# A change to a kernel

A Trainium2 kernel in Tile. Each change is traced through the code before it is run; then its result is given, and at the end why.

## The inputs

From the reference program:

~~~python
D_MODEL = 1024
BATCH = 1
SEQ = 1024
DEPTH = 2
GRID_W = 64
CTX_LEN = 256
N_MIXERS = 2
N_Q_HEADS = 16
N_KV_HEADS = 4
HEAD_DIM = 128
ATTN_WIDTH = N_Q_HEADS * HEAD_DIM
KV_WIDTH = N_KV_HEADS * HEAD_DIM
ATTN_PROJ = 2 * ATTN_WIDTH + 2 * KV_WIDTH
WINDOW = 128
BLOCK = 128
ROPE_BASE = 10000.0
CONV_WIDTH = 2 * D_MODEL
CONV_PROJ = 3 * CONV_WIDTH
CONV_K = 31
EPS = 1e-6
kernel_name = "hybrid_swa_sink_conformer_prefix_dit"
_drawn_inputs = setup_inputs
def setup_inputs(seed: int = 0) -> dict:
    key = jax.random.key(seed)
    ks = jax.random.split(key, 20)
    n_attn = (DEPTH + N_MIXERS - 1) // N_MIXERS
    n_conv = DEPTH // N_MIXERS
    nrm = jax.random.normal
    f32 = jnp.float32
    return {
        "x": nrm(ks[0], (BATCH, SEQ, D_MODEL), f32),
        "c": nrm(ks[1], (BATCH, D_MODEL), f32),
        "ctx": nrm(ks[2], (BATCH, CTX_LEN, D_MODEL), f32),
        "c_ctx": nrm(ks[3], (D_MODEL,), f32),
        "ada_w": nrm(ks[4], (DEPTH, D_MODEL, 3 * D_MODEL), f32) * D_MODEL ** -0.5,
        "ada_b": nrm(ks[5], (DEPTH, 3 * D_MODEL), f32) * 0.01,
        "norm_g": 1.0 + 0.01 * nrm(ks[6], (DEPTH, D_MODEL), f32),
        "attn_w_in": nrm(ks[7], (n_attn, D_MODEL, ATTN_PROJ), f32) * D_MODEL ** -0.5,
        "attn_sink": nrm(ks[8], (n_attn, N_Q_HEADS), f32) * 0.5,
        "attn_w_out": nrm(ks[9], (n_attn, ATTN_WIDTH, D_MODEL), f32) * ATTN_WIDTH ** -0.5,
        "conv_w_in": nrm(ks[10], (n_conv, D_MODEL, CONV_PROJ), f32) * D_MODEL ** -0.5,
        "conv_b_in": nrm(ks[11], (n_conv, CONV_PROJ), f32) * 0.01,
        "conv_dw_w": nrm(ks[12], (n_conv, CONV_K, CONV_WIDTH), f32) * CONV_K ** -0.5,
        "conv_dw_b": nrm(ks[13], (n_conv, CONV_WIDTH), f32) * 0.01,
        "conv_ln_g": 1.0 + 0.01 * nrm(ks[14], (n_conv, CONV_WIDTH), f32),
        "conv_ln_b": nrm(ks[15], (n_conv, CONV_WIDTH), f32) * 0.01,
        "conv_w_out": nrm(ks[16], (n_conv, CONV_WIDTH, D_MODEL), f32) * CONV_WIDTH ** -0.5,
        "final_g": 1.0 + 0.01 * nrm(ks[17], (D_MODEL,), f32),
    }
def setup_inputs(seed=0):
    import zlib
    import numpy as np
    out = dict(_drawn_inputs(seed))
    spreads = {}
    factors = {'ada_b': 5.506,
     'norm_g': 8.0,
     'attn_sink': 8.0,
     'conv_b_in': 54.106,
     'conv_dw_b': 64.0,
     'conv_ln_g': 64.0,
     'conv_ln_b': 64.0,
     'final_g': 31.974}
    for name, (base, spread) in spreads.items():
        noise = np.random.default_rng([zlib.crc32(name.encode()), seed]).standard_normal(out[name].shape)
        drawn = base * np.exp(spread * noise) if base else spread * noise
        out[name] = __import__('jax').numpy.asarray(drawn.astype(out[name].dtype))
    for name, factor in factors.items():
        out[name] = (out[name] * factor).astype(out[name].dtype)
    return out
~~~

## The kernel

This version passes the check below. Parts that the changes do not touch are left out, as marked.

~~~python
from contextlib import ExitStack
from collections import deque
import numpy as np
import concourse.bass as bass
import concourse.tile as tile
from concourse import mybir
from concourse._compat import with_exitstack
F32 = mybir.dt.float32
F32R = mybir.dt.float32r
AF = mybir.ActivationFunctionType
ALU = mybir.AluOpType
P = 128
D = 1024
T = 1024
CT = 256
KT = D // P
NH = 16
NG = 4
HD = 128
AW = NH * HD
KW = NG * HD
CW = 2 * D
NJ = CW // P
TAPS = 31
EPS = 1e-6
SCALE = HD ** -0.5
NEG = -1.0e30
TB = T // P
ADA_FP = ((0, 0), (0, 1), (0, 2), (0, 3), (1, 0), (1, 1), (2, 0), (2, 1))
ADA_G = ()
FILL = (12, 15, 11, 12)
DEFER = 6
EARLY = 2
FIRST = 5
EARLY_ROWS = 7
EARLY_FROM = 1
KEEP = 8
BYBLOCK = 3
ZV = (1, 4, 7)
P_COST = 1.5
D_COST = 0.75
JSPLIT = 15
ZFROM = 8
EA = 2
LOWS = 5
LATE_FROM = 7
LN_AT = (1, 6, 7)
LN1_AT = ((0, 2), (1, 0), (1, 1))
class Pages:
    def __init__(self, pool, n, tag, words):
        self.pool, self.tag, self.words = pool, tag, words
        self.free_ = deque(range(n))
        self.at = {}
        self.count = 0
    def alloc(self, dt, shape=None, name="pg"):
        if not self.free_:
            raise RuntimeError(str([t[1].name for t in self.at.values()]))
        i = self.free_.popleft()
        self.count += 1
        t = self.pool.tile([P] + list(shape or [self.words]), dt, tag=f"{self.tag}{i}",
                           name=f"{name}_{self.tag}_{self.count}", bufs=1)
        self.at[id(t)] = (i, t)
        return t
    def free(self, *ts):
        for t in ts:
            i, _ = self.at.pop(id(t))
            self.free_.append(i)
class InOrder:
    def __init__(self, tc, eng):
        self.tc, self.eng, self.on = tc, eng, False
    def __getattr__(self, name):
        f = getattr(self.eng, name)
        def call(*a, **k):
            r = f(*a, **k)
            return self.tc.keep_in_program_order(r) if self.on else r
        return call
@with_exitstack
def backbone_kernel(
    ctx_stack: ExitStack,
    tc: tile.TileContext,
    x, c, ctx, c_ctx, ada_w, ada_b, norm_g, attn_w_in, attn_sink, attn_w_out,
    conv_w_in, conv_b_in, conv_dw_w, conv_dw_b, conv_ln_g, conv_ln_b, conv_w_out, final_g,
    k_cos, k_sin, k_mask, k_ident, k_sel,
    out,
):
    nc = tc.nc
    V, A, G, PE, SY = (InOrder(tc, e) for e in (nc.vector, nc.scalar, nc.gpsimd, nc.tensor, nc.sync))
    def pin(which):
        for k, e in zip("VAGPS", (V, A, G, PE, SY)):
            e.on = k in which
    PSUM = bass.MemoryType.PSUM
    cpool = ctx_stack.enter_context(tc.tile_pool(name="cpool", bufs=1))
    pgpool = ctx_stack.enter_context(tc.tile_pool(name="pages", bufs=1))
    ps = ctx_stack.enter_context(tc.tile_pool(name="ps", bufs=2, space=PSUM))
    dr = ctx_stack.enter_context(tc.tile_pool(name="dr", bufs=1, space=bass.MemoryType.DRAM))
    pg = Pages(pgpool, 45, "page", 1024)
    hp = Pages(pgpool, 6, "half", 528)
    uid = [0]
    def nm(s):
        uid[0] += 1
        return f"{s}_{uid[0]}"
    def ps_s():
        return ps.tile([P, 1024], F32, tag="s", name=nm("pss"), bufs=2)
    oflip = [0]
    def ps_o(i=None):
        if i is None:
            oflip[0] ^= 1
            i = oflip[0]
        return ps.tile([P, 512], F32, tag=f"o{i}", name=nm("pso"), bufs=1)
    def ps_g():
        return ps.tile([P, 512], F32, tag="g", name=nm("psg"), bufs=2)
    flip = [0]
    def ps_og():
        flip[0] ^= 1
        return ps_o() if flip[0] else ps_g()
    def ctile(shape, dt, name):
        return cpool.tile(shape, dt, tag=name, name=name, bufs=1)
    def small(shape, dt=F32, name="sm", bufs=2):
        return cpool.tile(shape, dt, tag=f"{name}", name=nm(name), bufs=bufs)
    def act(out, in_, func, **kw):
        return A.activation(out=out, in_=in_, func=func, **kw)
    def tt(eng, out, a, b, op):
        return eng.tensor_tensor(out=out, in0=a, in1=b, op=op)
    def stt(out, in0, scalar, in1, op0, op1):
        return V.scalar_tensor_tensor(out=out, in0=in0, scalar=scalar, in1=in1, op0=op0, op1=op1)
    def split_lo(eng, lo, full, hi):
        return tt(eng, lo, full, hi.bitcast(F32), ALU.subtract)
    ident = ctile([P, P], F32, "ident")
# ... lines 129 to 138 left out
    SY.dma_start(out=crow[0:8], in_=c.rearrange("o (r p) -> (o r) p", p=P))
    SY.dma_start(out=crow[8:16], in_=c_ctx.rearrange("(r p) -> r p", p=P))
# ... lines 141 to 143 left out
    G.memset(ones, 1.0)
    def rstd_of(ssum, n, width, between=lambda: None):
        ms = small([P, width], name=f"ms{width}")
        V.tensor_scalar(out=ms, in0=ssum, scalar1=1.0 / n, scalar2=EPS, op0=ALU.mult, op1=ALU.add)
# ... lines 148 to 154 left out
        tt(V, q, q, ms, ALU.mult)
        V.tensor_scalar(out=q, in0=q, scalar1=-0.5, scalar2=1.5, op0=ALU.mult, op1=ALU.add)
        r2 = small([P, width], name=f"r2{width}")
        tt(V, r2, r, q, ALU.mult)
        return r2
    def mm3(o, wh, wl, rh, rl, start, stop):
        PE.matmul(o, wh, rh, start=start, stop=False)
        PE.matmul(o, wh, rl, start=False, stop=False)
        PE.matmul(o, wl, rh, start=False, stop=stop)
    behind = []
    class WStream:
        def __init__(self, srcs, nraw=2, lo_eng=None, hp=False):
            self.hp = hp
            self.srcs = srcs
            self.raw, self.hl = {}, {}
            self.nl = self.ns = 0
            self.nraw = nraw
            self.lo_eng = lo_eng or (lambda i: V)
        def load(self):
            if self.nl >= len(self.srcs) or self.nl - self.ns >= self.nraw:
                return
            i = self.nl
            r = pg.alloc(F32, [KT, P], "wraw")
            SY.dma_start(out=r, in_=self.srcs[i].rearrange("(k p) n -> p k n", p=P))
            self.raw[i] = r
            self.nl += 1
        def split(self, low=None):
            if self.ns >= self.nl:
                return
            i = self.ns
            r = self.raw.pop(i)
            h, l = pg.alloc(F32R, [KT, P], "whi"), pg.alloc(F32R, [KT, P], "wlo")
            if self.hp:
                with tc.high_priority():
                    act(h, r, AF.Copy)
                    split_lo(self.lo_eng(i), l, r, h)
            else:
                ins = act(h, r, AF.Copy)
                if behind:
                    after(ins, anchor_exp)
                    after(split_lo(self.lo_eng(i), l, r, h), anchor_rec)
                elif low is not None:
                    low.append(lambda: (split_lo(self.lo_eng(i), l, r, h), pg.free(r)))
                else:
                    split_lo(self.lo_eng(i), l, r, h)
            if low is None or behind:
                pg.free(r)
            self.hl[i] = (h, l)
            self.ns += 1
        def need(self, i):
            while self.ns <= i:
                self.load()
                self.split()
            return self.hl[i]
        def done(self, i):
            pg.free(*self.hl.pop(i))
    W = attn_w_in[0]
    def wcol(c0):
        return W[:, c0:c0 + P]
    wk = [wcol(AW + g * P) for g in range(NG)]
    wv = [wcol(AW + KW + g * P) for g in range(NG)]
    chunks = []
    cidx = {}
    def add_chunk(key, src):
        cidx[key] = len(chunks)
        chunks.append(src)
    for key, src in (("k", 0), wk[0]), (("q", 0), wcol(0)), (("v", 0), wv[0]):
        add_chunk(key, src)
    for h in range(NH):
        zq = [(("z", h), wcol(AW + 2 * KW + h * P))]
        if h + 1 < NH:
            zq.insert(1 if h < 4 or h % 4 == 3 else 0, (("q", h + 1), wcol((h + 1) * P)))
        for key, src in zq:
            add_chunk(key, src)
        if h % 4 == 3 and h + 1 < NH:
            add_chunk(("k", h // 4 + 1), wk[h // 4 + 1])
            add_chunk(("v", h // 4 + 1), wv[h // 4 + 1])
    wsA = WStream(chunks, nraw=4, lo_eng=lambda i: V if i else G)
    NPR = KT // 2
    R = {}
    araw = {}
    def ada_load(pr, pages=range(4)):
        if pr not in R:
            R[pr] = hp.alloc(F32, None, "arow")
            araw[pr] = [pg.alloc(F32, [2, 2, 256], "araw") for _ in range(4)]
        for i in pages:
            for j in range(2):
                SY.dma_start(out=araw[pr][i][:, :, j],
                             in_=ada_w[0, i * 256:i * 256 + 256, j * D + pr * 256:j * D + pr * 256 + 256]
                             .rearrange("(k p) n -> p k n", p=P))
        for j in range(2 if 3 in pages else 0):
            SY.dma_start(out=R[pr][4:5, j * 256:j * 256 + 256], in_=ada_b[0:1, j * D + pr * 256:j * D + pr * 256 + 256])
    def load_rows(src, n):
        ts = [pg.alloc(F32, [1024], "x") for _ in range(n)]
        for i in range(n):
            SY.dma_start(out=ts[i], in_=src[i * P:(i + 1) * P, :])
        return ts
# ... lines 252 to 271 left out
    def idle(n):
        o = gb
        for _ in range(n):
            PE.matmul(o, zr[:, 0:P], zr, start=True, stop=True)
# ... lines 276 to 292 left out
    def sumsq(tok, acc):
        junk = pg.alloc(F32, [1024], "junk")
        act(junk, tok, AF.Square, accum_out=acc)
        pg.free(junk)
    squares = {}
    def square(ts, which):
        n = len(ts)
        if id(ts) not in squares:
            squares[id(ts)] = small([P, n], name=f"ssx{n}", bufs=2)
        for i in which:
            sumsq(ts[i], squares[id(ts)][:, i:i + 1])
    def normalise(ts, engs, between=lambda: None):
        r = rstd_of(squares.pop(id(ts)), D, len(ts), between)
        for i in range(len(ts)):
            if engs[i] is A:
                act(ts[i], ts[i], AF.Copy, scale=r[:, i:i + 1])
            else:
                engs[i].tensor_scalar(out=ts[i], in0=ts[i], scalar1=r[:, i:i + 1], scalar2=1.0, op0=ALU.mult, op1=ALU.mult)
# ... lines 311 to 315 left out
    V.tensor_copy(cf[:, :, 0:2], csv)
    def modulated(psrc, dsts, s, b, n, lo_eng):
        f = pg.alloc(F32, [1024], "hf")
        V.tensor_scalar(out=f[:, 0:n], in0=psrc, scalar1=s, scalar2=b, op0=ALU.mult, op1=ALU.add)
        for dh, dl, view in dsts:
            act(dh, view(f), AF.Copy)
            split_lo(lo_eng, dl, view(f), dh)
        pg.free(f)
    def ada_split(pr, pages=range(4)):
        for i in pages:
            if (pr, i) not in ADA_FP:
                eng = G if (pr, i) in ADA_G else V
                raw = araw[pr][i]
                rv = raw.rearrange("p a b c -> p a (b c)")
                h, l = pg.alloc(F32R, [2, 512], "ahi"), pg.alloc(F32R, [2, 512], "alo")
                act(h, rv, AF.Copy)
                split_lo(eng, l, rv, h)
                pg.free(raw)
                araw[pr][i] = (h, l)
    ada_o, ada_n = {}, {}
    def ada_mm(pr, pages=range(4)):
        if pr not in ada_o:
            ada_o[pr], ada_n[pr] = ps_o(0), 0
# ... lines 339 to 367 left out
    def turn(ts, kt, bank):
        tp = bank()
        for i in range(len(ts)):
            PE.transpose(tp[:, i * P:(i + 1) * P], ts[i][:, kt * P:(kt + 1) * P], ident)
        return tp
    def x_tiles(*todo):
        fs = []
        for tp, kt, half, eng in todo:
# ... lines 376 to 383 left out
        for f, (tp, kt, half, eng) in zip(fs, todo):
# ... lines 385 to 387 left out
    def x_tile(tp, kt, half, eng):
        if half == 0:
            Hh.append(pg.alloc(F32R, [1024], "hh"))
            Hl.append(pg.alloc(F32R, [1024], "hl"))
        sl = slice(half * 512, half * 512 + 512)
        m, i = mods[kt // 2], kt % 2
        with tc.high_priority():
            modulated(tp, [(Hh[kt][:, sl], Hl[kt][:, sl], lambda f: f[:, 0:512])], m[:, 2 + i, 0:1], m[:, i, 0:1], 512, eng)
# ... lines 396 to 411 left out
    def x_mm(kt, half, acc, which):
        sl = slice(half * 512, half * 512 + 512)
        for n in which:
            w = wsA.hl[n]
            mm3(acc[n], w[0][:, kt], w[1][:, kt], Hh[kt][:, sl], Hl[kt][:, sl], kt == 0, kt == KT - 1)
    def rope_start(o, sl, pool=hp, q=A):
        qe, qs, m = (pool.alloc(F32, None, "rope") for _ in range(3))
        e, w, r = qe[:, 0:512], qs[:, 0:512], m[:, 0:512]
        act(e, o, AF.Copy)
        q.dma_start(out=w[0:64], in_=e[64:128])
        q.dma_start(out=w[64:128], in_=e[0:64])
        tt(V, r, o, cos[:, sl], ALU.mult)
        return pool, (qe, qs, m), w, r
    def rope_end(started, sl, dh, dl, eng, rest=G):
        pool, pgs, w, r = started
        tt(rest, w, w, sin[:, sl], ALU.mult)
        tt(eng, r, r, w, ALU.add)
        act(dh, r, AF.Copy)
        split_lo(rest, dl, r, dh)
        pool.free(*pgs)
    def rope(o, sl, dh, dl, eng):
        rope_end(rope_start(o, sl), sl, dh, dl, eng)
    acc0 = [sa[:, 0:512], sa[:, 512:1024], ga]
# ... lines 435 to 437 left out
    low = []
# ... lines 439 to 496 left out
    SY.dma_start(out=cos, in_=k_cos)
    SY.dma_start(out=sin, in_=k_sin)
# ... lines 499 to 524 left out
    lo, hi = slice(0, 512), slice(512, 1024)
# ... lines 526 to 529 left out
    def vt_split(vf, n, dh, dl):
        tp = ps_o()
        for i in range(n // P):
            PE.transpose(tp[:, i * P:(i + 1) * P], vf[:, i * P:(i + 1) * P], ident)
        t3 = tp[:, 0:n].rearrange("p (a b) -> p a b", b=P)
        act(dh, t3, AF.Copy)
        split_lo(V, dl, t3, dh)
# ... lines 537 to 540 left out
    V.tensor_scalar(out=nsink, in0=sink, scalar1=-1.0, scalar2=None, op0=ALU.mult)
    ozd = dr.tile([NH, P, T], F32, tag="ozd", name="ozd")
    vpgs = []
    def load_vecs():
        vecs_pg = hp.alloc(F32, None, "vecs")
        vecs = vecs_pg[:, 0:P]
        SY.dma_start(out=vecs[0:48], in_=conv_b_in.rearrange("o (r p) -> (o r) p", p=P))
        SY.dma_start(out=vecs[48:64], in_=conv_dw_b.rearrange("o (r p) -> (o r) p", p=P))
        SY.dma_start(out=vecs[64:80], in_=conv_ln_g.rearrange("o (r p) -> (o r) p", p=P))
        SY.dma_start(out=vecs[80:96], in_=conv_ln_b.rearrange("o (r p) -> (o r) p", p=P))
        ab_pg = hp.alloc(F32, None, "adab")
        abrow = ab_pg[:, 0:P]
        SY.dma_start(out=abrow[0:8], in_=ada_b[0:1, 2048:3072].rearrange("o (r p) -> (o r) p", p=P))
        SY.dma_start(out=abrow[8:32], in_=ada_b[1:2, :].rearrange("o (r p) -> (o r) p", p=P))
        vpgs[:] = [vecs_pg, ab_pg]
    def turn_vecs():
        vecs, abrow = (t[:, 0:P] for t in vpgs)
        tp = ps_o()
        PE.transpose(tp[:, 0:96], vecs[0:96], ident[0:96, 0:96])
        V.tensor_copy(vt[:, 0:96], tp[:, 0:96])
        tp = ps_o()
        PE.transpose(tp[:, 0:32], abrow[0:32], ident[0:32, 0:32])
        V.tensor_copy(abt, tp[:, 0:32])
        hp.free(*vpgs)
# ... lines 565 to 567 left out
    gd = [dr.tile([1, D], F32, tag=f"gd{i}", name=f"gd{i}") for i in range(2)]
    mod1 = ctile([P, 16], F32, "mod1")
    acc_a = mask_pg[:, 768:1024]
    ada_raw = [cpool.tile([P, n], F32, tag=t, name=t + "_raw", bufs=1)[:, 0:256]
               for t, n in (("dww", NJ * TAPS), ("wsum", NJ * 16))]
    anchor = []
    anchor_scale = []
    anchor_exp, anchor_rec = [], []
    def after(ins, anchor=anchor):
        if anchor:
            tc.add_manual_dep(ins.ins, anchor[0].ins.name, mybir.DependencyInfo(
                mybir.DependencyClass.NoSync, mybir.DependencyReason.DATA), reason="behind the softmax")
    def ada_rest():
        todo = [(l, c0) for l, c0 in [(0, 2048 + 256 * i) for i in range(4)] + [(1, 256 * i) for i in range(12)]]
        todo = [(l, c0, kt) for l, c0 in todo for kt in range(KT)]
        def load(i):
            l, c0, kt = todo[i]
            SY.dma_start(out=ada_raw[i % 2], in_=ada_w[l, kt * P:(kt + 1) * P, c0:c0 + 256])
        load(0)
        for i, (l, c0, kt) in enumerate(todo):
# ... lines 588 to 603 left out
            if c0 >= 2048:
                g = hp.alloc(F32R, None, "gsum")
                after(act(g[:, 0:256], acc_a, AF.Copy), anchor_exp)
                after(split_lo(V, g[:, 256:512], acc_a, g[:, 0:256]), anchor_rec)
            yield
            o = ps_o()
# ... lines 610 to 617 left out
            else:
                for b in range(2):
                    PE.matmul(o[:, b:b + 1], acc_a[:, b * P:b * P + P], ones[:, 0:1], start=True, stop=True)
                V.tensor_copy(mod1[:, c0 // P:c0 // P + 2], o[:, 0:2])
    adag = ada_rest()
    Wo = attn_w_out[0]
    Wp = conv_w_out[0]
    NK = NJ // 2
    wolA, wolC = (dr.tile([2, NK, P, 2, 512], F32, tag=n, name=n) for n in ("wolA", "wolC"))
    def pair_rows(ap, m, kk):
        return ap[kk * 256:kk * 256 + 256, m * 512:m * 512 + 512].rearrange("(a p) n -> p a n", p=P)
    def low_parts():
        items = [(pair_rows(w, m, kk), d[m, kk]) for w, d in ((Wo, wolA), (Wp, wolC)) for m in range(2) for kk in range(NK)]
        for src, dst in items:
            raw = pg.alloc(F32, [2, 512], "low")
            SY.dma_start(out=raw, in_=src)
            yield "open"
            for b in range(2):
                hi = hp.alloc(F32R, None, "lhi")
                after(act(hi[:, 0:512], raw[:, b], AF.Copy), anchor_exp)
                after(split_lo(G, raw[:, b], raw[:, b], hi[:, 0:512]), anchor_scale)
                hp.free(hi)
                if b == 0:
                    yield "open"
            SY.dma_start(out=dst, in_=raw)
            pg.free(raw)
            yield "shut"
    subs = [(h, m) for h in range(2) for m in range(2)]
    seqB = [(s, kk) for s in range(len(subs)) for kk in range(NK)]
    later = deque()
    def proj_attn():
        st, oz = {}, {}
        todo = {"load": 0, "split": 0}
        def load(i):
            s, kk = seqB[i]
            h, m = subs[s]
            w, wl = pg.alloc(F32, [2, 512], "wo"), pg.alloc(F32R, [2, 512], "wol")
            SY.dma_start(out=w, in_=pair_rows(Wo, m, kk))
            SY.dma_start(out=wl.bitcast(F32), in_=wolA[m, kk])
            st[i] = [w, wl]
            if m == 0:
                f = pg.alloc(F32, [2, 512], "ozf")
                SY.dma_start(out=f, in_=ozd[2 * kk:2 * kk + 2, :, h * 512:h * 512 + 512].rearrange("a p n -> p a n"))
                oz[(h, kk)] = f
        def split(i):
            s, kk = seqB[i]
            h, m = subs[s]
            w, wl = st[i]
            wh = pg.alloc(F32R, [2, 512], "woh")
            act(wh, w, AF.Copy)
            pg.free(w)
            st[i] = (wh, wl)
            if m == 0:
                f = oz[(h, kk)]
                oh, ol = pg.alloc(F32R, [2, 512], "ozh"), pg.alloc(F32R, [2, 512], "ozl")
                act(oh, f, AF.Copy)
                split_lo(V, ol, f, oh)
                pg.free(f)
                oz[(h, kk)] = (oh, ol)
        def ahead(i, nl, ns):
            while todo["load"] <= min(i + nl, len(seqB) - 1):
                load(todo["load"])
                todo["load"] += 1
            while todo["split"] <= min(i + ns, len(seqB) - 1):
                split(todo["split"])
                todo["split"] += 1
        def block(s, kk, b, acc, w, o):
            for e in range(2):
                lh, ll = (t[:, e, b * P:b * P + P] for t in o)
                for a, c in ((lh, w[0]), (lh, w[1]), (ll, w[0])):
                    PE.matmul(acc, a, c[:, e], start=kk == 0 and e == 0 and a is lh and c is w[0],
                              stop=kk == NK - 1 and e == 1 and a is ll)
                    yield
        for i in range(EA):
            ahead(i, 0, -1)
            yield
        ahead(0, 1, 0)
        yield
        banks = {4: ps_g(), 5: ps_g()}
# ... lines 697 to 704 left out
        held = []
        xr = None
        for i, (s, kk) in enumerate(seqB):
# ... lines 708 to 753 left out
        SY.dma_start(out=x1d[rows, ns], in_=t)
        junk = hp.alloc(F32, None, "junk")
# ... lines 756 to 787 left out
    x1d = dr.tile([T, D], F32, tag="x1d", name="x1d")
# ... lines 789 to 791 left out
    def early_proj():
        pg.free(*Hh, *Hl, cos, sin)
        for v in projA:
            if v == "early":
                break
            yield
# ... lines 798 to 800 left out
    def gemm_half(wc, half, o):
        wh, wl = wc
        sl = slice(half * 512, half * 512 + 512)
        for kt in range(KT):
            PE.matmul(o, wh[:, kt], Hh[kt][:, sl], start=kt == 0, stop=False)
            yield
            PE.matmul(o, wh[:, kt], Hl[kt][:, sl], start=False, stop=False)
            yield
            PE.matmul(o, wl[:, kt], Hh[kt][:, sl], start=False, stop=kt == KT - 1)
            yield
# ... lines 811 to 828 left out
        def tail():
            if half == 2:
                vt_split(f, CT, *(c[:, i].rearrange("p (a b) -> p a b", b=P) for i in (2, 3)))
            else:
                vt_split(f, 512, *(t[:, half * 4:half * 4 + 4] for t in d))
            hp.free(f)
        return tail
    def target(kind, n):
        if kind == "q":
            qt[n] = d = (pg.alloc(F32R, [1024], "qh"), pg.alloc(F32R, [1024], "ql"))
        elif kind == "k":
            kvt[n] = [pg.alloc(F32R, [1024], "kh"), pg.alloc(F32R, [1024], "kl"), pg.alloc(F32R, [4, CT], "kvc")]
            d = kvt[n][0:2]
        elif kind == "v":
            kvt[n] += [pg.alloc(F32R, [TB, P], "vh"), pg.alloc(F32R, [TB, P], "vl")]
            d = kvt[n][3:5]
        else:
            zt[n] = d = pg.alloc(F32, [1024], "zs")
        return d
    def gemm_ctx(wc, o):
        for kt in range(KT):
            h, l = (t[:, kt % 4] for t in Hc[kt // 4])
            for a, b in ((0, h), (0, l), (1, h)):
                PE.matmul(o[:, 0:CT], wc[a][:, kt], b, start=kt == 0 and a == 0 and b is h, stop=kt == KT - 1 and a == 1)
                yield
    PARTS = {"q": (0, 1), "z": (0, 1), "k": (0, 1, 2), "v": (2, 0, 1)}
    def job(key):
        kind, n = key
        i = cidx[key]
        wc = wsA.need(i)
        d = target(kind, n)
        wsA.load()
        late = None
        for half in PARTS[kind]:
            o = ps_g()
            gh = gemm_ctx(wc, o) if half == 2 else gemm_half(wc, half, o)
            for m, _ in enumerate(gh):
                yield
                if m == DEFER - 1 and late:
                    late()
            if half == PARTS[kind][0] and wsA.ns <= i + 1:
                wsA.split()
                wsA.load()
            late = finish(kind, n, half, o, d)
            ready.add((kind, n, half))
        if late:
            vlate[n] = late
        wsA.done(i)
        if key == ("v", NG - 1):
            for t in Hc:
                pg.free(*t)
    def run(gen):
        for _ in gen:
            pass
    fillq = deque()
    finished = set()
    def fill(n, until=None):
        while n > 0 and fillq and until not in finished:
            try:
                next(fillq[0][1])
                n -= 1
            except StopIteration:
                finished.add(fillq.popleft()[0])
    ready = set()
    def enqueue(key):
        fillq.append((key, job(key)))
    ptile = {}
    def scores(h, qb):
        g = h // 4
        q = qt[h]
        kk = kvt[g]
        c = kk[2]
        k0, k1 = max(qb - 1, 0), min(qb + 1, TB - 1)
        nw = (k1 - k0 + 1) * P
        s = ps_s()
        w0 = 512 - nw
        qsl = slice(qb * P, qb * P + P)
        ksl = slice(k0 * P, k0 * P + nw)
        for n, (a, b) in enumerate(((0, 0), (0, 1), (1, 0))):
            PE.matmul(s[:, w0:512], q[a][:, qsl], kk[b][:, ksl], start=n == 0, stop=n == 2)
            PE.matmul(s[:, 512:768], q[a][:, qsl], c[:, b], start=n == 0, stop=n == 2)
        p = pg.alloc(F32, [1024], "p")
        sc8 = small([P, 3], name="sc", bufs=6)
        nmx, l0, ri = (sc8[:, i:i + 1] for i in range(3))
        w = nw + CT
        G.tensor_copy(p[:, w:w + 1], nsink[:, h:h + 1])
        sc = dict(scale=-SCALE, scalar=nsink[:, h:h + 1], op0=ALU.add, op1=ALU.min, accum_out=nmx)
        if qb == TB - 1:
            ttr = V.tensor_tensor_reduce(
                out=p[:, 0:w].rearrange("p (a b) -> p a b", a=2),
                in0=s[:, w0:768].rearrange("p (a b) -> p a b", a=2),
                in1=mask.rearrange("p (a b) -> p a b", a=2)[:, :, 0:256],
                **sc)
        else:
            ttr = V.tensor_tensor_reduce(out=p[:, 0:w], in0=s[:, w0:768], in1=mask[:, 640 - w:640], **sc)
        anchor_exp[:] = [act(p[:, 0:w + 1], p[:, 0:w + 1], AF.Exp, bias=nmx, scale=-1.0, accum_out=l0)]
        anchor_rec[:] = [V.reciprocal(ri, l0)]
        anchor_scale[:] = [G.tensor_scalar(out=p[:, 0:w], in0=p[:, 0:w], scalar1=ri, scalar2=1.0, op0=ALU.mult, op1=ALU.mult)]
        ptile[(h, qb)] = p
    def transposes(h, qb):
        p = ptile.pop((h, qb))
        k0, k1 = max(qb - 1, 0), min(qb + 1, TB - 1)
        nb = k1 - k0 + 1
        tb = ps_s()
        ql = qb % 4
        rels = []
        for kb in range(k1, k0 - 1, -1):
            rel = 1 - (kb - qb)
            rels.append(rel)
            PE.transpose(tb[:, rel * P:(rel + 1) * P], p[:, (kb - k0) * P:(kb - k0 + 1) * P], ident)
        for i in range(2):
            PE.transpose(tb[:, (3 + i) * P:(4 + i) * P], p[:, (nb + i) * P:(nb + i + 1) * P], ident)
        pg.free(p)
        tv = tb[:, 0:640].rearrange("p (a b) -> p a b", b=P)
        for r0, r1 in (((0, 2), (3, 5)) if qb == 0 else ((1, 5),) if qb == TB - 1 else ((0, 5),)):
            b0 = 1 + ql + 4 * r0
            bs = slice(b0, b0 + 4 * (r1 - r0 - 1) + 1, 4)
            act(pthi[:, bs], tv[:, r0:r1], AF.Copy)
            anchor[:] = [split_lo(V, ptlo[:, bs], tv[:, r0:r1], pthi[:, bs])]
    def pv(h, half):
        g = h // 4
        while ("z", h, half) not in ready:
            fill(1)
        c, vh, vl = kvt[g][2:5]
        o = ps_o()
        q0 = half * 4
        work = [(*(c[:, n, i * P:i * P + P] for n in (2, 3)), slice(13 + 4 * i, 17 + 4 * i), slice(0, 512)) for i in range(2)]
        for kb in range(max(q0 - 1, 0), min(q0 + 4, TB - 1) + 1):
            qa, qz = max(kb - 1, q0), min(kb + 1, q0 + 3)
            b0 = 1 + 4 * (1 - (kb - qa)) + (qa - q0)
            n = qz - qa + 1
            if n == 1 and kb > qa:
                work.append((vh[:, kb], vl[:, kb], slice(0, 5, 4), slice(256, 512)))
            elif n == 1:
                work.append((vh[:, kb], vl[:, kb], slice(9, 22, 12), slice(0, 256)))
            else:
                work.append((vh[:, kb], vl[:, kb], slice(b0, b0 + 5 * (n - 1) + 1, 5),
                             slice((qa - q0) * P, (qz - q0 + 1) * P)))
        for n, (a, b, ps_, os_) in enumerate(work):
            last = n == len(work) - 1
            PE.matmul(o[:, os_], a, pthi[:, ps_], start=n == 0, stop=False)
            PE.matmul(o[:, os_], a, ptlo[:, ps_], start=False, stop=False)
            PE.matmul(o[:, os_], b, pthi[:, ps_], start=False, stop=last)
        sl = slice(half * 512, half * 512 + 512)
        oz = hp.alloc(F32, None, "oz")
        stt(oz[:, 0:512], o, 0.5, zt[h][:, sl], ALU.mult, ALU.mult)
        SY.dma_start(out=ozd[h, :, sl], in_=oz[:, 0:512])
        hp.free(oz)
        if half:
            pg.free(zt.pop(h))
            pg.free(*qt.pop(h))
# ... lines 980 to 984 left out
    o = ps_o(0)
    run(gemm_ctx(wsA.hl[0], o))
    rope_end(rk0, lo, *(t[:, lo] for t in d0[0]), V, V)
    tails.append(finish("v", 0, 1, acc1[2], d0[2]))
    rope_end(rq0, lo, *(t[:, lo] for t in d0[1]), V, V)
    rq1 = rope_start(acc1[1], hi, pg, SY)
    finish("k", 0, 2, o, d0[0])
    rk1 = rope_start(acc1[0], hi, hp, SY)
    o = ps_o(1)
    run(gemm_ctx(wsA.hl[2], o))
    tails.append(finish("v", 0, 2, o, d0[2]))
    rope_end(rq1, hi, *(t[:, hi] for t in d0[1]), V, V)
    rope_end(rk1, hi, *(t[:, hi] for t in d0[0]), V, V)
    for i in range(3):
        wsA.done(i)
    wsA.nraw = 2
    wsA.load()
    load_vecs()
    fill(6)
    tails[0]()
    fill(3)
    scores(0, 0)
    tails[1]()
    fill(3)
    tails[2]()
    fill(3)
    scores(0, 1)
    fill(4)
    steps = [(h, qb) for h in range(NH) for qb in range(TB)]
    lows = low_parts()
    lstate = ["shut"]
    pvq = deque()
    for _ in range(2):
        next(adag)
    for i, (h, qb) in enumerate(steps):
        if i == 3:
            turn_vecs()
            behind.append(1)
        if qb == 0:
            for n in (() if h % 4 == 3 else (h + 1,) if h % 4 or not h else (h, h + 1)):
                for key in ((("z", n), ("q", n + 1)) if n < 4 or n % 4 == 3 else (("q", n + 1), ("z", n))):
                    if key[1] < NH:
                        enqueue(key)
        if (h, qb) == (NH - 1, EARLY_FROM):
            run(lows)
            for _ in range(EA + 1):
                next(projA)
            fillq.append((("wo", 0), early_proj()))
        if lstate[0] == "open" or h and (h % 4 < 3 or qb < LOWS):
            lstate[0] = next(lows, "shut")
        nxt = steps[i + 1] if i + 1 < len(steps) else None
        regroup = nxt and nxt[1] == 0 and nxt[0] % 4 == 0
        ahead = steps[i + 2] if i + 2 < len(steps) else None
        if ahead and ahead[1] == 0:
            fill(1000, ("q", h + 1))
        if ahead and ahead[0] // 4 == h // 4:
            scores(*ahead)
        if not regroup:
            fill(FILL[0 if h < 4 else 1 if h % 4 == 0 else 2 if h < 12 else 3])
        if pvq:
            pv(*pvq.popleft())
        if regroup:
            g = nxt[0] // 4
            old = kvt[g - 1]
            run(job(("k", g)))
            transposes(h, qb)
            run(job(("v", g)))
            pv(h, 1)
            pg.free(*old)
            scores(*nxt)
            vlate.pop(g)()
            scores(*ahead)
            continue
        transposes(h, qb)
        if qb % 4 == 3:
            pvq.append((h, qb // 4))
        for _ in range(2 if qb == 1 or qb == 6 and h % 2 else 1):
            next(adag, None)
    while pvq:
        fill(12)
        pv(*pvq.popleft())
    behind.clear()
    fill(1000)
    pg.free(*kvt[NG - 1])
    pg.free(mask_pg)
    def gate_rows(i):
        t = pg.alloc(F32, [1024], "gate")
        SY.dma_start(out=t, in_=gd[i].partition_broadcast(P).rearrange("p o d -> p (o d)"))
        return t
    for _ in adag:
# ... lines 1075 to 1080 left out
        SY.dma_start(out=dwr[i][0:TAPS, :], in_=conv_dw_w[0, :, i * 1024:(i + 1) * 1024])
    def turn_taps(q):
        o = ps_o()
        for i in range(4):
            j = q * 4 + i
            PE.transpose(o[:, i * 32:(i + 1) * 32], dwr[j // 8][0:32, (j % 8) * P:(j % 8 + 1) * P], ident[0:32, 0:32])
        V.tensor_copy(dww[:, q * 4:q * 4 + 4, :], o[:, 0:128].rearrange("p (a b) -> p a b", b=32)[:, :, 0:TAPS])
        if q == 3:
            pg.free(*dwr)
            sum_taps()
    for q in range(4):
        later.append(lambda q=q: turn_taps(q))
# ... lines 1093 to 1104 left out
    zsd = dr.tile([NJ, P, T], F32, tag="zsd", name="zsd")
    ubuf, usbuf = [], []
    for t in ("pthi", "ptlo"):
        f = cpool.tile([P, 5, 528], F32, tag=t, name=nm("ubuf"), bufs=1)
# ... lines 1109 to 1114 left out
    def sum_taps():
        V.tensor_copy(wsum[:, :, 0:1], dww[:, :, 0:1])
        tt(V, wsum[:, :, 1:16], dww[:, :, 2:31:2], dww[:, :, 1:30:2], ALU.add)
    dwb2 = ctile([P, NJ], F32, "dwb2")
    V.tensor_scalar(out=dwb2, in0=vt[:, 48:64], scalar1=2.0, scalar2=None, op0=ALU.mult)
# ... lines 1120 to 1124 left out
    def v2(ap):
        return ap.rearrange("p (a b) -> p a b", b=256)
    def conv_dve(j, n0, n1):
# ... lines 1128 to 1140 left out
        def chain(ins):
            nonlocal last
            if last is not None:
                tc.add_manual_dep(ins.ins, last.ins.name, mybir.DependencyInfo(
                    mybir.DependencyClass.NoSync, mybir.DependencyReason.DATA), reason="interleave")
            last = ins
# ... lines 1147 to 1201 left out
    def conv_unit(j, n0, n1, whole=None):
        if (j, n0) not in conv:
            st = {"done": False, "us": None, "n0": n0, "n1": whole or n1}
            conv[(j, n0)] = st
            if whole and whole > n1:
                conv[(j, n1)] = st
            pq.append(conv_pool(j, n0, whole or n1))
        opened.add((j, n0))
        dq.append(conv_dve(j, n0, n1))
    rot = [0]
    budget = {"d": 0.0, "p": 0.0}
    def pump(q, key, dt, cost):
        budget[key] = min(budget[key] + dt, 30.0)
        while q and budget[key] >= cost:
            try:
                next(q[0])
                budget[key] -= cost
            except StopIteration:
                q.popleft()
    def advance(dt):
        pump(pq, "p", dt, P_COST)
        pump(dq, "d", dt, D_COST)
    def vh(j, half):
        return vpg[j][:, :, half * 256:half * 256 + 256]
# ... lines 1226 to 1273 left out
    def late_seq():
        yield from layer_norm(0)
        for j in range(JSPLIT, NJ):
            conv_unit(j, 256, 512)
        while dq or pq:
            advance(2.6)
            yield 2.6
        yield from layer_norm(1)
# ... lines 1282 to 1284 left out
        for _ in range(opened_gates):
# ... lines 1286 to 1307 left out
        wh, wl = wsB.need(i)
# ... lines 1309 to 1349 left out
        def __missing__(self, key):
            return sigp[:, key[1]]
    sigt = SigHalves()
    pending = []
    def late_step():
        if pending:
            pending.clear()
            ln_run(5.2, len(late) in LN_AT)
            late.append(1)
    def late_now():
        if ("a", NJ - 1) not in border[:cur[0]]:
            return
        late0.append(1)
        if len(late0) == LATE_FROM:
            while dq or pq:
                advance(2.6)
            late.append(1)
        if late:
            pending.append(1)
    wst, gst, x2 = {}, {}, {}
    def tok_rows(ap, h, b):
        n0 = h * 256 + b % 2 * P
        return ap.rearrange("(n a) d -> a n d", a=2)[b // 2, n0:n0 + P]
    def w_load(i):
        s, kk = seqB[i]
        m = subs[s][1]
        w, wl = pg.alloc(F32, [2, 512], "wo"), pg.alloc(F32R, [2, 512], "wol")
        SY.dma_start(out=w, in_=pair_rows(Wp, m, kk))
        SY.dma_start(out=wl.bitcast(F32), in_=wolC[m, kk])
        wst[i] = [w, wl]
    def w_split(i):
        w, wl = wst[i]
        wh = pg.alloc(F32R, [2, 512], "woh")
        act(wh, w, AF.Copy)
        pg.free(w)
        wst[i] = (wh, wl)
    def g_split(s, k):
        h, m = subs[s]
        if (h, k) not in gst:
            t = pg.alloc(F32R, [2, 2, 256], "gs")
            act(t[:, 0], vh(k, h), AF.Copy)
            split_lo(V, t[:, 1], vh(k, h), t[:, 0])
            gst[(h, k)] = t
            vdone(k, h)
    def vdone(k, h):
        if h:
            pg.free(vpg.pop(k))
# ... lines 1397 to 1411 left out
        junk = hp.alloc(F32, None, "junk")
        act(junk[:, 0:n], t[:, cs], AF.Square, accum_out=ss[:, m + part:m + part + 1])
        hp.free(junk)
    def weigh(m, b, eng, c0=0, n=512):
        t = x2[(m, b // 2)][:, b % 2, c0:c0 + n]
        tt(eng, t, t, fg[:, m * 512 + c0:m * 512 + c0 + n], ALU.mult)
    def root(ss, i):
        act(ss[:, 4:5], ss[:, i:i + 1], AF.Sqrt)
    def refine(ss, i):
        V.reciprocal(ss[:, 5:6], ss[:, 4:5])
        stt(ss[:, 6:7], ss[:, 5:6], ss[:, i:i + 1], ss[:, 5:6], ALU.mult, ALU.mult)
        stt(ss[:, 7:8], ss[:, 6:7], -3.0, ss[:, 5:6], ALU.add, ALU.mult)
    def scaled(s, b, m, eng, q):
        t, r = x2[(m, b // 2)], x2[b][:, 7:8]
        if eng is A:
            act(t[:, b % 2], t[:, b % 2], AF.Copy, scale=r)
        else:
            V.tensor_scalar(out=t[:, b % 2], in0=t[:, b % 2], scalar1=r, scalar2=None, op0=ALU.mult)
        q.dma_start(out=tok_rows(out[0], subs[s][0], b)[:, m * 512:m * 512 + 512], in_=t[:, b % 2])
        if b % 2:
            used.append(t)
# ... lines 1433 to 1469 left out
    def bgB(s, kk):
        ln_run(14.0, (s, kk) in LN1_AT)
    def proj_out():
        todo = {"load": 0, "split": 0, "g": 0}
        def ahead(i, nl, ns, ng):
            while todo["load"] <= min(i + nl, len(seqB) - 1):
                w_load(todo["load"])
                todo["load"] += 1
            while todo["split"] <= min(i + ns, len(seqB) - 1):
                w_split(todo["split"])
                todo["split"] += 1
            while todo["g"] <= min(i + ng, len(seqB) - 1):
                s, kk = seqB[todo["g"]]
                for e in range(2):
                    g_split(s, 2 * kk + e)
                todo["g"] += 1
# ... lines 1486 to 1491 left out
        held = []
        for i, (s, kk) in enumerate(seqB):
# ... lines 1494 to 1501 left out
            gh = [gst[(h, 2 * kk + e)] for e in range(2)]
            def block(b, part=None, kk=kk, wh=wh, wl=wl, gh=gh, acc=acc):
                if isinstance(acc[b], list) and part is None:
                    for part in range(2):
# ... lines 1506 to 1522 left out
                            def mm(b, part=None):
                                for f in held:
                                    f(b, part)
# ... lines 1526 to 1547 left out
    def bgA(s, kk):
        if s == 2 and kk == 6:
            wsB.load()
            wsB.load()
        if s == 3 and kk >= 5:
            wsB.split()
        for _ in range(2 if kk >= 2 else 0):
            if later:
                later.popleft()()
# ... lines 1557 to 1587 left out
    SY.dma_start(out=fg, in_=final_g.partition_broadcast(P))
    V.tensor_scalar(out=fg, in0=fg, scalar1=-0.5, scalar2=None, op0=ALU.mult)
    while len([1 for j, h in yready if h == 0]) < NJ:
# ... lines 1591 to 1595 left out
    grid_w, base, half = 64, 10000.0, HD // 2
# ... lines 1597 to 1613 left out
_INS = ["x", "c", "ctx", "c_ctx", "ada_w", "ada_b", "norm_g", "attn_w_in", "attn_sink", "attn_w_out",
        "conv_w_in", "conv_b_in", "conv_dw_w", "conv_dw_b", "conv_ln_g", "conv_ln_b", "conv_w_out", "final_g"]
_OUTS = [((1, T, D), "float32")]
def kernel(**inputs):
# ... lines 1618 to 1622 left out
    for name, a in named:
        arrays[f"in_{name}_dram"] = np.ascontiguousarray(a)
        args.append(nc.dram_tensor(f"in_{name}_dram", a.shape, mybir.dt.from_np(a.dtype), kind="ExternalInput").ap())
    for i, (shape, dtype) in enumerate(_OUTS):
        dt = mybir.dt.from_np(np.dtype(dtype))
        args.append(nc.dram_tensor(f"out_{i}_dram", shape, dt, kind="ExternalOutput").ap())
# ... lines 1629 to 1633 left out
~~~

## The check

Each version is built for the chip and then run in the instruction-level simulator with its race detector on. The run must end, and the outputs must be finite and agree with the reference within bounds. A version can fail by a data race, a semaphore race, a deadlock, NaN or inf, wrong values, a read of memory that it has not written, or a refusal by the build. The simulator fills memory that was never written with NaN and refuses most reads of bytes that still belong to an earlier tile. Tile gives a tile its slot at its first write; tiles of one tag take their slots in the order in which the code first writes them, while other ready work may be reordered; a deadlock over slots is found when the kernel is built.

## Change 1, to the kernel above

~~~diff
--- before.py
+++ after.py
@@ -26,6 +26,7 @@
 SCALE = HD ** -0.5
 NEG = -1.0e30
 TB = T // P
+BRIEF = ("araw", "x", "junk", "hf", "rope", "arow")
 ADA_FP = ((0, 0), (0, 1), (0, 2), (0, 3), (1, 0), (1, 1), (2, 0), (2, 1))
 ADA_G = ()
 FILL = (12, 15, 11, 12)
@@ -47,24 +48,33 @@
 LN_AT = (1, 6, 7)
 LN1_AT = ((0, 2), (1, 0), (1, 1))
 class Pages:
-    def __init__(self, pool, n, tag, words):
-        self.pool, self.tag, self.words = pool, tag, words
-        self.free_ = deque(range(n))
+    def __init__(self, tag, words):
+        self.tag, self.words = tag, words
+        self.free_ = deque()
+        self.first = deque()
         self.at = {}
         self.count = 0
+    def add(self, pool, n, tag, first=False):
+        slots = [(pool, f"{tag}{i}", first) for i in range(n)]
+        (self.first if first else self.free_).extend(slots)
+        return slots
+    def drop(self, slots):
+        for slot in slots:
+            (self.first if slot[2] else self.free_).remove(slot)
     def alloc(self, dt, shape=None, name="pg"):
-        if not self.free_:
+        own = self.first if name in BRIEF and self.first else self.free_ or self.first
+        if not own:
             raise RuntimeError(str([t[1].name for t in self.at.values()]))
-        i = self.free_.popleft()
+        slot = own.popleft()
         self.count += 1
-        t = self.pool.tile([P] + list(shape or [self.words]), dt, tag=f"{self.tag}{i}",
-                           name=f"{name}_{self.tag}_{self.count}", bufs=1)
-        self.at[id(t)] = (i, t)
+        t = slot[0].tile([P] + list(shape or [self.words]), dt, tag=slot[1],
+                         name=f"{name}_{self.tag}_{self.count}", bufs=1)
+        self.at[id(t)] = (slot, t)
         return t
     def free(self, *ts):
         for t in ts:
-            i, _ = self.at.pop(id(t))
-            self.free_.append(i)
+            slot, _ = self.at.pop(id(t))
+            (self.first if slot[2] else self.free_).append(slot)
 class InOrder:
     def __init__(self, tc, eng):
         self.tc, self.eng, self.on = tc, eng, False
@@ -93,8 +103,20 @@
     pgpool = ctx_stack.enter_context(tc.tile_pool(name="pages", bufs=1))
     ps = ctx_stack.enter_context(tc.tile_pool(name="ps", bufs=2, space=PSUM))
     dr = ctx_stack.enter_context(tc.tile_pool(name="dr", bufs=1, space=bass.MemoryType.DRAM))
-    pg = Pages(pgpool, 45, "page", 1024)
-    hp = Pages(pgpool, 6, "half", 528)
+    pg, hp, pp = Pages("page", 1024), Pages("half", 528), Pages("prob", 642)
+    pg.add(pgpool, 42, "page")
+    hp.add(pgpool, 6, "half")
+    stage = [None, []]
+    def swap(name, *kinds):
+        if stage[0] is not None:
+            for pages, slots in stage[1]:
+                pages.drop(slots)
+            stage[0].close()
+        stage[0] = ExitStack()
+        pool = stage[0].enter_context(tc.tile_pool(name=name, bufs=1, reuse_waits="tile"))
+        stage[1] = [(pages, pages.add(pool, n, f"{name}{k}", first)) for k, (pages, n, first) in enumerate(kinds)]
+        ctx_stack.callback(lambda s=stage[0]: s.close())
+    swap("front", (pg, 3, True))
     uid = [0]
     def nm(s):
         uid[0] += 1
@@ -161,7 +183,7 @@
         PE.matmul(o, wh, rh, start=start, stop=False)
         PE.matmul(o, wh, rl, start=False, stop=False)
         PE.matmul(o, wl, rh, start=False, stop=stop)
-    behind = []
+    behind, put_off = [], deque()
     class WStream:
         def __init__(self, srcs, nraw=2, lo_eng=None, hp=False):
             self.hp = hp
@@ -182,6 +204,8 @@
             if self.ns >= self.nl:
                 return
             i = self.ns
+            while put_off:
+                put_off.popleft()()
             r = self.raw.pop(i)
             h, l = pg.alloc(F32R, [KT, P], "whi"), pg.alloc(F32R, [KT, P], "wlo")
             if self.hp:
@@ -192,12 +216,12 @@
                 ins = act(h, r, AF.Copy)
                 if behind:
                     after(ins, anchor_exp)
-                    after(split_lo(self.lo_eng(i), l, r, h), anchor_rec)
+                    put_off.append(lambda: (after(split_lo(self.lo_eng(i), l, r, h)), pg.free(r)))
                 elif low is not None:
                     low.append(lambda: (split_lo(self.lo_eng(i), l, r, h), pg.free(r)))
                 else:
                     split_lo(self.lo_eng(i), l, r, h)
-            if low is None or behind:
+            if low is None and not behind:
                 pg.free(r)
             self.hl[i] = (h, l)
             self.ns += 1
@@ -205,6 +229,8 @@
             while self.ns <= i:
                 self.load()
                 self.split()
+            while put_off:
+                put_off.popleft()()
             return self.hl[i]
         def done(self, i):
             pg.free(*self.hl.pop(i))
@@ -627,21 +653,23 @@
     def pair_rows(ap, m, kk):
         return ap[kk * 256:kk * 256 + 256, m * 512:m * 512 + 512].rearrange("(a p) n -> p a n", p=P)
     def low_parts():
-        items = [(pair_rows(w, m, kk), d[m, kk]) for w, d in ((Wo, wolA), (Wp, wolC)) for m in range(2) for kk in range(NK)]
-        for src, dst in items:
-            raw = pg.alloc(F32, [2, 512], "low")
-            SY.dma_start(out=raw, in_=src)
-            yield "open"
-            for b in range(2):
+        items = [(w[kk * 256 + e * P:kk * 256 + e * P + P, m * 512:m * 512 + 512], d[m, kk, :, e])
+                 for w, d in ((Wo, wolA), (Wp, wolC)) for m in range(2) for kk in range(NK) for e in range(2)]
+        got, held = deque(), []
+        for i in range(len(items) + 2):
+            if i >= 2:
+                raw, dst = got.popleft()
                 hi = hp.alloc(F32R, None, "lhi")
-                after(act(hi[:, 0:512], raw[:, b], AF.Copy), anchor_exp)
-                after(split_lo(G, raw[:, b], raw[:, b], hi[:, 0:512]), anchor_scale)
-                hp.free(hi)
-                if b == 0:
-                    yield "open"
-            SY.dma_start(out=dst, in_=raw)
-            pg.free(raw)
-            yield "shut"
+                after(act(hi[:, 0:512], raw, AF.Copy), anchor_exp)
+                after(split_lo(G, raw, raw, hi[:, 0:512]), anchor_scale)
+                SY.dma_start(out=dst, in_=raw)
+                hp.free(hi, held.pop(0))
+            if i < len(items):
+                held.append(hp.alloc(F32, None, "low"))
+                raw = held[-1][:, 0:512]
+                SY.dma_start(out=raw, in_=items[i][0])
+                got.append((raw, items[i][1]))
+            yield
     subs = [(h, m) for h in range(2) for m in range(2)]
     seqB = [(s, kk) for s in range(len(subs)) for kk in range(NK)]
     later = deque()
@@ -664,14 +692,19 @@
             h, m = subs[s]
             w, wl = st[i]
             wh = pg.alloc(F32R, [2, 512], "woh")
-            act(wh, w, AF.Copy)
+            ins = act(wh, w, AF.Copy)
+            if behind:
+                after(ins, anchor_exp)
             pg.free(w)
             st[i] = (wh, wl)
             if m == 0:
                 f = oz[(h, kk)]
                 oh, ol = pg.alloc(F32R, [2, 512], "ozh"), pg.alloc(F32R, [2, 512], "ozl")
-                act(oh, f, AF.Copy)
-                split_lo(V, ol, f, oh)
+                ins = act(oh, f, AF.Copy)
+                low = split_lo(V, ol, f, oh)
+                if behind:
+                    after(ins, anchor_exp)
+                    after(low)
                 pg.free(f)
                 oz[(h, kk)] = (oh, ol)
         def ahead(i, nl, ns):
@@ -907,7 +940,7 @@
         for n, (a, b) in enumerate(((0, 0), (0, 1), (1, 0))):
             PE.matmul(s[:, w0:512], q[a][:, qsl], kk[b][:, ksl], start=n == 0, stop=n == 2)
             PE.matmul(s[:, 512:768], q[a][:, qsl], c[:, b], start=n == 0, stop=n == 2)
-        p = pg.alloc(F32, [1024], "p")
+        p = pp.alloc(F32, None, "p")
         sc8 = small([P, 3], name="sc", bufs=6)
         nmx, l0, ri = (sc8[:, i:i + 1] for i in range(3))
         w = nw + CT
@@ -938,13 +971,15 @@
             PE.transpose(tb[:, rel * P:(rel + 1) * P], p[:, (kb - k0) * P:(kb - k0 + 1) * P], ident)
         for i in range(2):
             PE.transpose(tb[:, (3 + i) * P:(4 + i) * P], p[:, (nb + i) * P:(nb + i + 1) * P], ident)
-        pg.free(p)
+        pp.free(p)
         tv = tb[:, 0:640].rearrange("p (a b) -> p a b", b=P)
         for r0, r1 in (((0, 2), (3, 5)) if qb == 0 else ((1, 5),) if qb == TB - 1 else ((0, 5),)):
             b0 = 1 + ql + 4 * r0
             bs = slice(b0, b0 + 4 * (r1 - r0 - 1) + 1, 4)
             act(pthi[:, bs], tv[:, r0:r1], AF.Copy)
             anchor[:] = [split_lo(V, ptlo[:, bs], tv[:, r0:r1], pthi[:, bs])]
+        while put_off:
+            put_off.popleft()()
     def pv(h, half):
         g = h // 4
         while ("z", h, half) not in ready:
@@ -1003,6 +1038,7 @@
     fill(6)
     tails[0]()
     fill(3)
+    swap("prob", (pp, 3, False), (hp, 2, False))
     scores(0, 0)
     tails[1]()
     fill(3)
@@ -1012,7 +1048,6 @@
     fill(4)
     steps = [(h, qb) for h in range(NH) for qb in range(TB)]
     lows = low_parts()
-    lstate = ["shut"]
     pvq = deque()
     for _ in range(2):
         next(adag)
@@ -1030,8 +1065,8 @@
             for _ in range(EA + 1):
                 next(projA)
             fillq.append((("wo", 0), early_proj()))
-        if lstate[0] == "open" or h and (h % 4 < 3 or qb < LOWS):
-            lstate[0] = next(lows, "shut")
+        if h and (h % 4 < 3 or qb < LOWS) and i % 3:
+            next(lows, None)
         nxt = steps[i + 1] if i + 1 < len(steps) else None
         regroup = nxt and nxt[1] == 0 and nxt[0] % 4 == 0
         ahead = steps[i + 2] if i + 2 < len(steps) else None
@@ -1046,20 +1081,27 @@
         if regroup:
             g = nxt[0] // 4
             old = kvt[g - 1]
+            pg.free(*old[0:2])
             run(job(("k", g)))
             transposes(h, qb)
-            run(job(("v", g)))
+            new = job(("v", g))
+            for _ in range(22):
+                next(new)
             pv(h, 1)
-            pg.free(*old)
+            pg.free(*old[2:])
+            run(new)
             scores(*nxt)
+            scores(*ahead)
             vlate.pop(g)()
-            scores(*ahead)
             continue
         transposes(h, qb)
         if qb % 4 == 3:
             pvq.append((h, qb // 4))
-        for _ in range(2 if qb == 1 or qb == 6 and h % 2 else 1):
+        for _ in range(2 if qb == 1 or qb == 6 and h % 2 or qb in (4, 6) and 4 <= h < 12 else 1):
             next(adag, None)
+    swap("back", (pg, 3, False))
+    while put_off:
+        put_off.popleft()()
     while pvq:
         fill(12)
         pv(*pvq.popleft())
~~~

### Trace

1. Hunks in order.
 - `BRIEF` names short-lived tiles. `Pages` now holds slots from several pools, in two deques (`first`, `free_`).
 - Pools: 42 pages, 6 halves, and a staged pool: "front" 3 pages, "prob" 3 × 642 words plus 2 halves, "back" 3 pages.
 - `WStream.split`: the low part is put on `put_off` while `behind` is set; `need`, `split`, `transposes` and the code after the loop drain it.
 - `low_parts`: single 128-row pieces on `hp`, two in flight.
 - `proj_attn.split`: added `after` edges.
 - `scores`/`transposes`: p comes from `pp`.
 - Regroup: old K freed early, V job interleaved with `pv`, `vlate` later. The `adag` pace changes.

2. Bytes of the staged pool. Front and back are 3 × 4096 = 12288 per partition. Prob is 3 × 2568 + 2 × 2112 = 11928; with 2568 rounded to 2592 it is 12000. Neither exceeds the three pages removed from the old 45, so the SBUF total does not grow.

3. Does p fit in 642 words? `w = nw + CT` is at most 384 + 256 = 640, and `p[:, w:w + 1]` touches word 640. Transposes read up to (3+2)*128 = 640. At qb 7, w is 512. It fits.

4. Are three p slots enough? Before the loop (0,0) and (0,1) are live. Each trip adds `scores(*ahead)`, giving 3, and `transposes` returns to 2. At qb 6 of h 3, ahead is (4,0), another group, so nothing is added and one remains. At qb 7 `transposes` brings 0, then nxt and ahead make 2. The maximum is 3, and `pp.free(p)` matches `pp.alloc`.

5. Does a swap drop a slot still in use? `drop` calls `remove`, which raises if the slot is out.
 - At "prob", the front slots go first to names in `BRIEF`. The visible pg rope user, `rq1 = rope_start(acc1[1], hi, pg, SY)`, is freed by `rope_end(rq1, ...)` before the swap. A long-lived tile reaches `first` only if `free_` is empty; the early page count rests on left-out lines (x_tiles, ada_mm), which cannot be summed here.
 - At "back", the three p are free, since `transposes(15,7)` ran. The two halves must be free as well, which the next two steps examine.

6. `low_parts` by hand: 2 weights × 2 m × 8 kk × 2 e = 64 items, 66 trips. Trips 0 and 1 load into two halves. Trip 2 pops item 0, allocates `hi`, splits in place on G, stores, frees `hi` and `held.pop(0)` (item 0), then loads item 2. Trips 64 and 65 drain. `run(lows)` at (15,1) finishes it, so no "low" half is held at "back". Steady use is 2 halves plus one `hi`, against 2 extra slots: old headroom is kept. Destination `d[m, kk, :, e]` is [P, 512] and holds rows kk*256 + e*128 + p, which is what `pair_rows` gives as [p, a=e]. Both pieces are issued before `proj_attn` reads `wolA[m, kk]`, and Tile orders a tracked DRAM tile's readers behind its writers.

7. Other halves alive at "back". `adag` keeps `gsum` across a `yield`. Nexts: 2 + 125 + 16 + 8 + 12 = 163. There are 128 items in 16 groups; one yield per item and one per group would be 144, but lines 588 to 603 are left out. `finish` tails of q, k and v jobs end earlier; z(15) is enqueued at h 14 and completes before `early_proj`. What the evac parts hold over a yield is left out. No printed line leaves a half out.

8. Page budget in the attention loop, now 42. Fixed: Hh and Hl 16, Hc 4, cos and sin 2, mask 1 = 23. With one group's 5, that is 28. The worst moment is near (5,0): q4, q5, q6 and z4 give 7, so 35. Weights: current pair 2, next pair 2, put-off raw 1, raws 2 = 7. The sum is exactly 42. Old count: 35 + 6 (raw already freed) + 3 p + 1 low = 45, exactly the old pool. The constants agree, and each `split` drains an older put-off raw before allocating.

9. Regroup at h = 3, g = 1. Freed: `old[0:2]`. All scores of group 0 are issued by then (the last, (3,7), at qb 5), so no later code reads old K. Left: 23 + 3 + q3, q4 (4) + z3 (1) = 31; new K 3 gives 34; weights at most 7 give 41. After `done` (−2) and the drain in `transposes` (−1): 38. V target 2: 40. `pv` frees 3 and `old[2:]` frees 3, before the V job's next split. It fits in 42.

10. Does the half-run V job deadlock over the two "g" banks? After 22 of `gemm_ctx`'s 24 yields, one g tile is open. `pv(h, 1)` may call `fill(1)` if z is not ready, and a z job would take more g tiles. But at qb 6, `fill(1000, ("q", h + 1))` ran; for h 3, 7 and 11 the enqueue order is z(h), then q(h+1), so z(h) is complete. `pv` therefore only takes an "o" tile. It reads `kvt[g - 1][2:5]`, freed only afterwards.

11. The low part put off: who writes `l` before a matmul reads it? The job calls `wsA.need(i)`, which now drains `put_off` before returning `hl[i]`; the matmuls follow. Direct reads of `wsA.hl` occur before `behind` is set at i == 3. The lambda's `i, l, r, h` are locals of one call, so no late rebinding. With the guard `low is None and not behind`, r is freed once: by the put-off lambda when behind, by the `low` lambda when `low` is given, and by the guard's own `pg.free(r)` otherwise. No wsA chunk needs splitting after the loop drain, and `wsB.split` drains too.

12. Could the new `after` edges form a cycle? `after(split_lo(...))` uses `anchor`, an earlier traced V instruction, and wsA chunks with i > 0 use V. In `proj_attn`, `anchor_exp` is on A and so is `act`; `low` is on V. In `low_parts`, `anchor_scale` is on G, as is its split. Every edge points to an older instruction on the same engine, so these edges by themselves close no loop. `anchor` is set, since transposes of steps 0 to 2 precede `behind`.

13. `vlate.pop(g)()` now follows both scores. Its V blocks are first read by a later `pv`; `scores` reads only K, context K and q. Its half stays held a little longer, and no half is allocated between.

14. The `proj_attn` preload at (15,1): 16 + 2 + 1 + 5 + 2 + 1 and one weight pair 2 = 29; two loads and one split add 7, peak 8. That is 37, below 42. Hh, Hl, cos and sin are freed when `early_proj` starts.

15. Reused bytes: "prob" is opened after "front" closes, and "back" after "prob", with `reuse_waits="tile"`. Whether other pools lie between is not printed. Ordering a new tile behind the old owner is Tile's work, so nothing is charged to it.

16. Weighing. No printed line gives a certain fault. The riskiest new access is the matmul read of a put-off `wl`, closed by the drain in `need`; the riskiest build point is the `remove` in `drop`, where the visible users are all freed first. The budget meeting 42 exactly, as the old met 45, supports a consistent design. The forecast is a pass, with the left-out front stage as the main doubt.

Verdict before the run: it passes the check (chance of passing: 77 in 100).

### Result

The version passed the check.

## Why change 1 passed

A near version read memory that it had not written, or went out of bounds:

~~~text
RuntimeError: Attempt to read data for sbuf tensor wlo_page_172_2775 (id: 371) accessed memory that's potentially conflicting with
  - wraw_page_157_2250 (line 70, id: 321)
~~~

From that version to this one:

~~~diff
--- before.py
+++ after.py
@@ -230,4 +230,6 @@
                 self.load()
                 self.split()
+            while put_off:
+                put_off.popleft()()
             return self.hl[i]
         def done(self, i):
~~~

Once `behind` is set, `split` no longer traces the low part. It queues `put_off.append(lambda: (after(split_lo(self.lo_eng(i), l, r, h)), pg.free(r)))`, yet stores `self.hl[i] = (h, l)` at once. Tile orders a reader only behind writers traced earlier and gives a tile its slot at its first write. So the lambda must run before any matmul on `l` is traced.

`split` drains only older entries, before appending its own, and `transposes` drains when it is next called. A job may reach `need` before either. The two lines in `need`, `while put_off:` and `put_off.popleft()()`, standing before `return self.hl[i]`, put the write ahead of every use in `job`.

The near version differs by exactly those two lines. Its message has a read of `wlo_page_172_2775`, a low weight tile, touching bytes of `wraw_page_157_2250`, an older raw weight tile. That fits matmuls traced on a `wlo` whose split was still queued. Which job issued the read is not named; a likely one is a job whose chunk was split since the last `transposes`: `run(new)` splits a chunk whose job the next step's `fill` can start before `transposes`.

On a chip. No chip run of this version is shown, and a pass in the simulator leaves that open.

The trace in hindsight. Step 11 decided it: it quotes the drain in `need` before `hl[i]` is returned, the very lines the near version lacks.

Step 10 holds: "22 of `gemm_ctx`'s 24 yields" counts right (KT 8 × 3), and its early stop is within the context half.

Step 13 holds: `vlate` is delayed past only `scores(*ahead)`, which takes its tile from `pp` and allocates no half. The printed lines show no step of the trace to be false.

Steps 3, 4 and 6 recount: 640 + 1 words, 3 slots, 64 items.

Steps 5, 7, 8 and 14 lean on left-out lines or estimates; the pass settles that the pages suffice and that no dropped slot was in use. Step 15's reuse of bytes under `reuse_waits` is settled for the simulator only.

To carry over. When a change defers the instruction that writes a tile but publishes the tile at once, check that every path handing the tile to a reader first runs the deferred write.
